# A change to a kernel

A Trainium2 kernel in raw Bass. Each change is traced through the code before it is run; then its result is given, and at the end why.

## The inputs

From the reference program:

~~~python
D_MODEL = 1024
BATCH = 1
SEQ = 512
DEPTH = 2
DEC_BATCH = 1
DEC_SEQ = 32
PAST_LEN = 256
CHUNK = 64
A_PAST_CHUNKS = 8
N_HEADS_A = 8
HEAD_DIM_A = 64
REL_MIN = -(CHUNK - 1)
REL_MAX = 2 * CHUNK
N_REL = REL_MAX - REL_MIN + 1
N_HEADS_B = 4
HEAD_K_B = 64
HEAD_V_B = 128
GATE_RANK = 16
GATE_NORM = 16.0
CONV_W = 31
D_FF = 4 * D_MODEL
N_AB_LAYERS = (DEPTH + 1) // 2
N_C_LAYERS = DEPTH // 2
EPS = 1e-6
WA = N_HEADS_A * HEAD_DIM_A
KB = N_HEADS_B * HEAD_K_B
VB = N_HEADS_B * HEAD_V_B
P_AB = 3 * WA + 2 * KB + 2 * VB + GATE_RANK
kernel_name = "chunk_band_gla_conformer_hybrid_step"
_drawn_inputs = setup_inputs
def setup_inputs(seed: int = 0) -> dict:
    key = jax.random.key(seed)
    ks = jax.random.split(key, 32)
    def nrm(k, shape, scale):
        return jax.random.normal(k, shape, jnp.float32) * scale
    la_len = min(A_PAST_CHUNKS * CHUNK, PAST_LEN)
    return {
        "x_prompt": nrm(ks[0], (BATCH, SEQ, D_MODEL), 1.0),
        "x_sample": nrm(ks[1], (DEC_BATCH, DEC_SEQ, D_MODEL), 1.0),
        "cache_a_k": nrm(ks[2], (N_AB_LAYERS, DEC_BATCH, la_len, N_HEADS_A, HEAD_DIM_A), 1.0),
        "cache_a_v": nrm(ks[3], (N_AB_LAYERS, DEC_BATCH, la_len, N_HEADS_A, HEAD_DIM_A), 1.0),
        "state_b": nrm(ks[4], (N_AB_LAYERS, DEC_BATCH, N_HEADS_B, HEAD_K_B, HEAD_V_B), 0.5),
        "cache_c": nrm(ks[5], (N_C_LAYERS, DEC_BATCH, CONV_W - 1, D_MODEL), 0.5),
        "norm_mix_g": 1.0 + nrm(ks[6], (DEPTH, D_MODEL), 0.02),
        "norm_ffn_g": 1.0 + nrm(ks[7], (DEPTH, D_MODEL), 0.02),
        "w_in_ab": nrm(ks[8], (N_AB_LAYERS, D_MODEL, P_AB), D_MODEL ** -0.5),
        "a_q_norm_g": 1.0 + nrm(ks[9], (N_AB_LAYERS, HEAD_DIM_A), 0.02),
        "a_k_norm_g": 1.0 + nrm(ks[10], (N_AB_LAYERS, HEAD_DIM_A), 0.02),
        "a_rel_bias": nrm(ks[11], (N_AB_LAYERS, N_HEADS_A, N_REL), 0.5),
        "b_gate_w_up": nrm(ks[12], (N_AB_LAYERS, GATE_RANK, KB), GATE_RANK ** -0.5),
        "b_gate_b": nrm(ks[13], (N_AB_LAYERS, KB), 0.1),
        "b_out_norm_g": 1.0 + nrm(ks[14], (N_AB_LAYERS, HEAD_V_B), 0.02),
        "w_out_ab": nrm(ks[15], (N_AB_LAYERS, D_MODEL, D_MODEL), D_MODEL ** -0.5),
        "c_w_pw1": nrm(ks[16], (N_C_LAYERS, D_MODEL, 2 * D_MODEL), D_MODEL ** -0.5),
        "c_b_pw1": nrm(ks[17], (N_C_LAYERS, 2 * D_MODEL), 0.02),
        "c_w_dw": nrm(ks[18], (N_C_LAYERS, CONV_W, D_MODEL), CONV_W ** -0.5),
        "c_b_dw": nrm(ks[19], (N_C_LAYERS, D_MODEL), 0.02),
        "c_ln_g": 1.0 + nrm(ks[20], (N_C_LAYERS, D_MODEL), 0.02),
        "c_ln_b": nrm(ks[21], (N_C_LAYERS, D_MODEL), 0.02),
        "c_w_pw2": nrm(ks[22], (N_C_LAYERS, D_MODEL, D_MODEL), D_MODEL ** -0.5),
        "c_b_pw2": nrm(ks[23], (N_C_LAYERS, D_MODEL), 0.02),
        "w_ffn_up": nrm(ks[24], (DEPTH, D_MODEL, D_FF), D_MODEL ** -0.5),
        "w_ffn_down": nrm(ks[25], (DEPTH, D_FF, D_MODEL), D_FF ** -0.5),
    }
def setup_inputs(seed=0):
    import zlib
    import numpy as np
    out = dict(_drawn_inputs(seed))
    spreads = {}
    factors = {'a_q_norm_g': 111.813,
     'b_out_norm_g': 16.531,
     'c_b_dw': 3.75,
     'c_ln_g': 141.157,
     'c_ln_b': 126.556,
     'c_b_pw2': 96.759,
     'norm_ffn_g': 5.043,
     'a_rel_bias': 4.889}
    for name, (base, spread) in spreads.items():
        noise = np.random.default_rng([zlib.crc32(name.encode()), seed]).standard_normal(out[name].shape)
        drawn = base * np.exp(spread * noise) if base else spread * noise
        out[name] = __import__('jax').numpy.asarray(drawn.astype(out[name].dtype))
    for name, factor in factors.items():
        out[name] = (out[name] * factor).astype(out[name].dtype)
    return out
~~~

## The kernel

This version passes the check below. Parts that the changes do not touch are left out, as marked.

~~~python
from contextlib import ExitStack
import concourse.bass as bass
from concourse import mybir
F32 = mybir.dt.float32
F32R = mybir.dt.float32r
ACT = mybir.ActivationFunctionType
ALU = mybir.AluOpType
AX = mybir.AxisListType
P = 128
D = 1024
KT = D // P
SEQ, DEC = 512, 32
TOK = SEQ + DEC
HALF = TOK // 2
TT = SEQ // P
NF = 4 * D // D
# ... lines 17 to 19 left out
PAST = 256
NREL = 192
RANK = 16
CONV = 31
PAD = CONV - 1
CW = SEQ + PAD + DEC + 2
# ... lines 26 to 29 left out
U_IN, U_OUT, U_FFN0 = 0, 12, 16
U_PW1 = U_FFN0 + 8 * NF
# ... lines 32 to 35 left out
X_MIX0, X_CAT, X_FFN0, X_MIX1, X_PW2, X_FFN1 = (8 * n for n in range(6))
V_MIX, V_FFN, V_B1, V_BDW, V_LNG, V_LNB, V_B2, V_GB, V_ON, V_QG, V_KG = 0, 16, 32, 48, 56, 64, 72, 80, 82, 83, 84
V_N = 85
T_Q, T_K, T_V, T_QB, T_KB, T_VB, T_GB = 0, 4, 8, 12, 14, 16, 20
N_PROJ = 24
def tile0(u):
    return 8 + 2 * u + (2 if u >= U_PW2 else 0)
def levels():
    return [64 >> n for n in range(7)]
def hybrid_kernel(nc, x_prompt, x_sample, cache_a_k, cache_a_v, state_b, cache_c, norm_mix_g, norm_ffn_g,
# ... lines 46 to 52 left out
    def sem(name):
        return ctx.enter_context(nc.semaphore(name))
    resid = sb(ctx, "resid", [P, KT, TOK])
# ... lines 56 to 70 left out
    vecs = sb(ctx, "vecs", [P, V_N])
# ... lines 72 to 81 left out
    sumsq = sb(ctx, "sumsq", [P, TOK])
    rstd = sb(ctx, "rstd", [P, CW])
    xn = sb(ctx, "xn", [P, 3, TOK])
    small = sb(ctx, "small", [P, 16])
    with ExitStack() as over:
        x_h = sb(over, "x_h", [P, KT, TOK], F32R)
        x_l = sb(over, "x_l", [P, KT, TOK], F32R)
        xf_h = sb(over, "xf_h", [P, KT, TOK], F32R)
        odd_h = sb(over, "odd_h", [P, KT, TOK], F32R)
        xf_l = sb(over, "xf_l", [P, KT, TOK], F32R)
# ... lines 92 to 107 left out
    with ExitStack() as over:
# ... lines 109 to 113 left out
        with ExitStack() as mix:
# ... lines 115 to 121 left out
            with ExitStack() as part:
                ck_rows = sb(part, "ck_rows", [P, 2, HA * DA])
                cv_rows = sb(part, "cv_rows", [P, 2, HA * DA])
                bias = sb(part, "bias", [P, 2, 512])
# ... lines 126 to 132 left out
        with ExitStack() as mix:
            glu = sb(mix, "glu", [P, KT, FW])
            cv = sb(mix, "cv", [P, KT, CW])
            sig = sb(mix, "sig", [P, 2, TOK])
# ... lines 137 to 141 left out
            ccn = sb(mix, "ccn", [PAD, 2, D])
        y_rows = sb(over, "y_rows", [P, 2, TT + 1, P])
        y_fin = sb(over, "y_fin", [P, 2, TOK])
    r_tok = xn[:, 0, :]
    gl_a, gl_b = xn[:, 0:2, :], xn[:, 2, :]
    lq, lone_q = (lq0, lq1), (sq[:, :, 0:TOK], lone_q1)
    ob_sqs = (sq[:, 0, 0:TOK], sq[:, 1, 0:TOK], xn[:, 1, :], xn[:, 2, :])
# ... lines 149 to 154 left out
    def slot(m):
        return ps[:, 2 * m:2 * m + 2, 0:HALF]
    def flat(m):
        return ps[:, 2 * m:2 * m + 2, :].rearrange("p a b -> p (a b)")
    def halves(ap):
        return ap.rearrange("p (a t) -> p a t", a=2)
    def sum_ps(n, w=HALF):
        return ps[:, 4 + 2 * n:6 + 2 * n, 0:w]
    def frames(c):
        return slice(c * P, c * P + (P if c < TT else DEC))
    def width(c):
        return P if c < TT else DEC
    x_landed = [sem(f"x_landed{c}") for c in range(TT + 1)]
    gains_landed, rows_landed = sem("gains_landed"), sem("rows_landed")
    late_landed = sem("late_landed")
    w_landed = [sem("w_landed0"), sem("w_landed1")]
    w_hi, w_lo = sem("w_hi"), sem("w_lo")
    consts = sem("consts")
    gains_T, gains_ready = sem("gains_T"), sem("gains_ready")
    r_ready = sem("r_ready")
    vec_T = sem("vec_T")
    vec_ready = sem("vec_ready")
    gemm_done = sem("gemm_done")
    slot_free = [sem("slot_free0"), sem("slot_free1")]
    sq_ready, sumsq_step, ms_ready, std_ready, rstd_ready = (sem(n) for n in (
        "sq_ready", "sumsq_step", "ms_ready", "std_ready", "rstd_ready"))
    xn_ready, xh_ready, xl_ready = sem("xn_ready"), sem("xh_ready"), sem("xl_ready")
    relu2_done, hidh_done, hidl_done = sem("relu2_done"), sem("hidh_done"), sem("hidl_done")
    wlr_hi, wlr_lo = sem("wlr_hi"), sem("wlr_lo")
    qk_sq_ready, qk_ms, qk_std, qk_norm = (sem(n) for n in ("qk_sq_ready", "qk_ms", "qk_std", "qk_norm"))
    rel_built, rel_stored, bias_landed, bias_ready = (sem(n) for n in (
        "rel_built", "rel_stored", "bias_landed", "bias_ready"))
    lr_done, lr_ready, gate_done, gate_abs, gate_min, gate_ln, bt_ready, eb_ready = (sem(n) for n in (
        "lr_done", "lr_ready", "gate_done", "gate_abs", "gate_min", "gate_ln", "bt_ready", "eb_ready"))
    rows_T = sem("rows_T")
    rows_out = [sem("rows_out_a"), sem("rows_out_v")]
    inverse_ready = sem("inverse_ready")
    silu_done, rows_made = sem("silu_done"), sem("rows_made")
    zeros_ready, lone_ready, lq1_ready, banks_zero, corners_ready = (sem(n) for n in (
        "zeros_ready", "lone_ready", "lq1_ready", "banks_zero", "corners_ready"))
    score_done, score_read, nmax_ready, exp_done, prob_ready, probT_done, probT_ready, o_done, o_copied = (
        sem(n) for n in ("score_done", "score_read", "nmax_ready", "exp_done", "prob_ready", "probT_done",
                         "probT_ready", "o_done", "o_copied"))
    lev_diff, lev_exp, lev_ready, kd_diff, kd_exp, kd_ready, kd_T, kd_rows_ready = (sem(n) for n in (
        "lev_diff", "lev_exp", "lev_ready", "kd_diff", "kd_exp", "kd_ready", "kd_T", "kd_rows_ready"))
    pairs_done, masked_done, pair_ready, kv_done, state_ready, ob_done, ob_ready = (sem(n) for n in (
        "pairs_done", "masked_done", "pair_ready", "kv_done", "state_ready", "ob_done", "ob_ready"))
    ob_sq, ob_gated, ob_ms, ob_std, ob_rstd, ob_spread, ob_cat = (sem(n) for n in (
        "ob_sq", "ob_gated", "ob_ms", "ob_std", "ob_rstd", "ob_spread", "ob_cat"))
    w_dw_hi, w_dw_lo, glu_hi, glu_lo, diag_ready, taps_done = (
        sem(n) for n in ("w_dw_hi", "w_dw_lo", "glu_hi", "glu_lo", "diag_ready", "taps_done"))
# ... lines 206 to 211 stand in the diff
    stored = sem("stored")
    def sum_flat(n):
        return ps[:, 4 + 2 * n:6 + 2 * n, :].rearrange("p a b -> p (a b)")
    def keys(n):
        return (n % 5 + 1) * P if n % 5 < TT else PAST + DEC
    def kd_bank(n):
        return 6 - 2 * n
# ... lines 219 to 231 left out
    def _(sp):
# ... lines 233 to 236 left out
        def load_parameters():
            for at, n, src in ((V_B1, 16, as_rows(c_b_pw1)), (V_BDW, 8, as_rows(c_b_dw)), (V_LNG, 8, as_rows(c_ln_g)),
                               (V_LNB, 8, as_rows(c_ln_b)), (V_B2, 8, as_rows(c_b_pw2)), (V_GB, 2, as_rows(b_gate_b)),
                               (V_ON, 1, b_out_norm_g)):
                sp.dma_start(vec_rows[at:at + n, :], src).then_inc(rows_landed, 16)
            for at, src in ((V_QG, a_q_norm_g), (V_KG, a_k_norm_g)):
                for b in range(2):
                    sp.dma_start(vec_rows[at:at + 1, b * DA:(b + 1) * DA], src).then_inc(rows_landed, 16)
# ... lines 245 to 250 left out
        def stream(u0, units, source, first=False):
            if first:
# ... lines 253 to 256 left out
            with sp.Fori(1 if first else 0, units // 2) as i:
                for s in range(2):
                    sp.wait_ge(w_lo, i * 2 + (u0 + s - 1))
                    sp.dma_start(w_raw[:, s], source(i * 2 + s)).then_inc(w_landed[s], 16)
        def columns(w, at=0):
            v = w_view(w)
            return lambda n: v[:, :, bass.ds(n * 256 + at, 256)]
        def ffn(layer, u0):
            for n, (way, c) in enumerate(FFN_ORDER):
                src = (columns(w_ffn_up[layer], c * D) if way == "up"
                       else columns(w_ffn_down[layer][c * D:(c + 1) * D, :]))
                stream(u0 + 4 * n, 4, src)
        stream(U_IN, 12, columns(w_in_ab[0]), first=True)
        sp.wait_ge(pairs_done, 10)
        stream(U_OUT, 4, columns(w_out_ab[0]))
        ffn(0, U_FFN0)
        stream(U_PW1, 8, columns(c_w_pw1[0]))
        stream(U_PW2, 4, columns(c_w_pw2[0]))
        ffn(1, U_FFN1)
# ... lines 276 to 284 left out
    def _(pool):
        steps = [0]
        def own(ins):
            ins.then_inc(p_step, 1)
            steps[0] += 1
            pool.wait_ge(p_step, steps[0])
# ... lines 291 to 297 left out
        own(pool.affine_select(out=ident[:], in_=ident[:], compare_op=ALU.not_equal, fill=1.0, base=0,
                               pattern=[[-1, P]], channel_multiplier=1))
# ... lines 300 to 313 left out
        def sum_squares(n, k, parity, first):
            pool.wait_ge(sq_ready, k + (8 * n + 1))
            if first:
                pool.tensor_copy(sumsq[:], sq[:, parity, 0:TOK]).then_inc(sumsq_step, 1)
            else:
                pool.wait_ge(sumsq_step, k + 8 * n)
                pool.tensor_tensor(sumsq[:], sumsq[:], sq[:, parity, 0:TOK], ALU.add).then_inc(sumsq_step, 1)
# ... lines 321 to 336 left out
        def load_bias(h):
            src = bass.AP(tensor=rel_dram.tensor, offset=h * P * 640 + P - 1, ap=[[640 - 1, P], [1, 512]])
            pool.dma_start(bias[:, h % 2, :], src).then_inc(bias_landed, 16)
            pool.wait_ge(bias_landed, 16 * (h + 1))
            pool.memset(bias[0:CHUNK, h % 2, 512 - CHUNK:512], NEG).then_inc(bias_ready, 1)
# ... lines 342 to 374 left out
        pool.wait_ge(gemm_done, tile0(U_PW1))
        pool.memset(glu[:, :, 0:PAD], 0.0).then_inc(glu_edges, 1)
        pool.tensor_copy(glu[:, :, PAD + SEQ:PAD + SEQ + PAD], cc_T[:]).then_inc(glu_edges, 1)
        pool.memset(glu[:, :, FW - 2:FW], 0.0).then_inc(glu_edges, 1)
        pool.wait_ge(slot_free[0], tile0(U_PW2) // 2)
        pool.wait_ge(slot_free[1], tile0(U_PW2) // 2)
# ... lines 381 to 385 left out
    def _(act):
        steps = [0]
        def own(ins):
            ins.then_inc(a_step, 1)
            steps[0] += 1
            act.wait_ge(a_step, steps[0])
        for at, src in ((V_MIX, norm_mix_g), (V_FFN, norm_ffn_g)):
            act.dma_start(vec_rows[at:at + 16, :], as_rows(src)).then_inc(gains_landed, 16)
        def split_hi(u, i, d):
            s = d % 2
            act.wait_ge(w_landed[s], i * 16 + 16 * (u // 2 + d // 2 + 1))
            if not (u == 0 and isinstance(i, int) and i == 0 and d < 2):
                act.wait_ge(gemm_done, i * 2 * 2 + (tile0(u + d - 2) + 2))
            act.activation(w_h[s][:], w_raw[:, s], ACT.Copy).then_inc(w_hi, 1)
        def phase(u0, units, evacuate, first=None):
            if first:
                for s in range(2):
                    split_hi(u0, 0, s + 1)
                    if s == 0:
                        first()
                    evacuate(0, s)
            with act.Fori(1 if first else 0, units // 2) as i:
                for s in range(2):
                    split_hi(u0, i, s + 1)
                    evacuate(i, s)
        def square(n, k, parity, ready, at):
            act.wait_ge(ready, at)
# ... lines 413 to 415 left out
        def resid_tile(k):
            return resid[:, k, :] if isinstance(k, int) else \
                resid[:, bass.ds(k, 1), :].rearrange("p o t -> p (o t)")
        def hi_gain(x0, xh, k, gain, ready, at):
            act.wait_ge(ready, at)
            act.activation(xh[:, k, :] if isinstance(k, int) else
                           xh[:, bass.ds(k, 1), :].rearrange("p o t -> p (o t)"), resid_tile(k), ACT.Copy,
                           scale=vecs[:, bass.ds(k + gain, 1)]).then_inc(xh_ready, 1)
        def frame_std(n):
            act.wait_ge(ms_ready, n + 1)
            act.activation(halves(sumsq[:]), sum_ps(0), ACT.Sqrt, bias=eps[:, 0:1]).then_inc(std_ready, 1)
        act.wait_ge(consts, 1)
        act.wait_ge(gains_ready, 1)
        for k in range(KT):
            hi_gain(0, x_h, k, V_MIX, slot_free[k % 2], k // 2 + 1)
            if k == 3:
                split_hi(0, 0, 0)
            square(0, k, k % 2, slot_free[k % 2], k // 2 + 1)
# ... lines 434 to 444 stand in the diff
                act.wait_ge(slot_free[m], i * 2 + (tile0(s) // 2 + 1))
                act.activation(qk_sq[:, bass.ds(t, 1), :], proj[:, bass.ds(t, 1), :], ACT.Square)\
                    .then_inc(qk_sq_ready, 1)
        def std_qk(i, s):
            act.wait_ge(qk_ms, i * 2 + (s + 1))
            act.wait_ge(qk_norm, i * 2 + (s + 2))
            act.activation(halves(sumsq[:]), sum_ps(s), ACT.Sqrt, bias=eps[:, 0:1]).then_inc(qk_std, 1)
        phase(0, 4, squares_qk, first=lambda: frame_std(0))
        phase(4, 6, std_qk)
# ... lines 454 to 456 left out
        for g in range(0, 17, 2):
            act.wait_ge(rows_T, g + 1)
            dst, src = rows_group(g)
            act.activation(dst, src, ACT.Copy).then_inc(rows_out[0], 1)
        def exp_scores(n):
# ... lines 462 to 464 left out
            act.activation(p, p, ACT.Exp, bias=small[0:M, 4 + b:5 + b], accum_out=small[0:M, 8 + b:9 + b])\
                .then_inc(exp_done, 1)
        def copy_probT(n):
# ... lines 468 to 472 left out
            ins = act.activation(prob_T[:, n % 2, 0:full], ps[:, 2 + n % 2, 0:full], ACT.Copy)
            if nk % P:
                ins = act.activation(prob_T[0:nk % P, n % 2, full:full + M], ps[0:nk % P, 2 + n % 2, full:full + M],
                                     ACT.Copy)
            ins.then_inc(probT_ready, 1)
        def copy_o(n):
# ... lines 479 to 481 left out
            act.activation(proj[b:b + DA, T_Q + h // 2, frames(c)], ps[b:b + DA, 4 + n % 2, 0:width(c)],
                           ACT.Copy).then_inc(o_copied, 1)
        def copy_lone_q(n):
            act.wait_ge(zeros_ready, 2 * (n + 1))
            for b in range(2):
                rows = slice(b * DKB, (b + 1) * DKB)
                ins = act.activation(lone_q[n][rows, b, :], proj[rows, T_QB + n, :], ACT.Copy)
            ins.then_inc(lone_ready, 1)
        def exp_decays(n):
            if n < 2:
                act.wait_ge(gate_done, n + 1)
                own(act.activation(halves(gl_a[:, n, :]), sum_ps(n), ACT.Abs, bias=vecs[:, V_GB + n:V_GB + n + 1]))
                act.activation(gl_a[:, n, :], gl_a[:, n, :], ACT.Exp, scale=-1.0).then_inc(gate_abs, 1)
            if n == 2:
                act.wait_ge(gate_abs, 2)
                act.activation(gl_a, gl_a, ACT.Ln, bias=1.0).then_inc(gate_ln, 1)
# ... lines 498 to 505 left out
            if 9 <= n < 23 and n % 2 == 1:
                l = (n - 9) // 2
                cols = slice(0, SEQ if l < 2 else TOK)
# ... lines 509 to 518 left out
        for n in range(2):
            act.wait_ge(kd_T, n + 1)
            src = kd_bank(n)
            act.activation(kd_rows[:, 0:TT, n * P:(n + 1) * P], ps[:, src, :].rearrange("p (c f) -> p c f", f=P),
                           ACT.Copy)
            act.activation(kd_rows[0:DEC, TT, n * P:(n + 1) * P], ps[0:DEC, src + 1, 0:P], ACT.Copy)\
# ... lines 525 to 529 left out
        def corners(d):
# ... lines 531 to 534 left out
            for n, w in enumerate(levels()[:3]):
                for j in range(0, M - w, 2 * w):
                    src = ps[j:j + w, n // 2, n % 2 * 256:n % 2 * 256 + 256].rearrange("p (b i) -> p b i", b=2)
                    ins = act.activation(masked[j:j + w, 6 * (d % 2), :, j + w:j + 2 * w], src[:, :, j + w:j + 2 * w],
                                         ACT.Copy, scale=DKB ** -0.5)
# ... lines 540 to 542 left out
        for m in range(20):
# ... lines 544 to 547 left out
            act.activation(proj[:, T_VB + h, frames(c)], ps[:, 4 + m % 2, 0:width(c)], ACT.Copy)\
# ... lines 549 to 558 left out
        for k in range(KT):
# ... lines 560 to 563 left out
            if k == 4:
                act.wait_ge(ob_ms, 1)
                act.activation(halves(rstd[:, 0:TOK]), sum_ps(0), ACT.Sqrt, bias=eps[:, 0:1])\
                    .then_inc(ob_std, 1)
            if k < 4:
                src = proj[:, T_Q + k, :]
            else:
# ... lines 571 to 583 stand in the diff
            base = 4 * 8 * layer + 8 * c
            def evacuate(i, s):
                for m in range(2):
                    act.wait_ge(slot_free[m], i * 2 + (tile0(u0 + s) // 2 + 1))
                    act.activation(relu2[:, m, :], relu[:, m, :], ACT.Square).then_inc(relu2_done, 1)
                    act.wait_ge(relu2_done, i * 4 + (base + 2 * s + m + 1))
                    act.activation(hid_h[c % 2][:, bass.ds(i * 4 + (2 * s + m), 1), :].rearrange("p o t -> p (o t)"),
                                   relu2[:, m, :], ACT.Copy).then_inc(hidh_done, 1)
            return evacuate
        def ffn(layer, u0, last):
            for n, (way, c) in enumerate(FFN_ORDER):
                u = u0 + 4 * n
                if way == "up":
                    phase(u, 4, hidden(layer, c, u), first=(lambda: frame_std(2 * layer + 1)) if c == 0 else None)
                elif c < NF - 1:
# ... lines 599 to 613 stand in the diff
            m = i * 2 + s
            for t in range(PE_TAPS):
                for part, w in ((diag_h, w_dw_h[:].bitcast(F32)), (diag_l, w_dw_l[:])):
                    w = w.rearrange("p k c -> p (k c)")
                    ins = act.activation(part[:, s, t, :], ident[:], ACT.Identity,
                                         scale=w[:, bass.ds(m * PE_TAPS + t, 1)])
            ins.then_inc(diag_ready, 1)
# ... lines 621 to 626 stand in the diff
                split_hi(U_PW1, i, s + 2)
                diagonals(i, s)
        gate(KT // 2 - 1, 0)
        split_hi(U_PW1, KT // 2 - 1, 2)
        diagonals(KT // 2 - 1, 0)
        act.wait_ge(taps_done, KT)
        diagonals(KT // 2 - 1, 1)
        gate(KT // 2 - 1, 1)
        act.wait_ge(taps_done, KT + 2)
        act.wait_ge(gemm_done, tile0(U_PW2) - 1)
        act.activation(ccn[:, 0, :], flat(0)[0:PAD, :], ACT.Copy).then_inc(slot_free[0], 1)
# ... lines 638 to 643 left out
        act.activation(rstd[:].rearrange("p (a t) -> p a t", a=2), sum_ps(1, CW // 2), ACT.Sqrt,
                       bias=eps[:, 0:1]).then_inc(cv_std, 1)
        for k in range(KT):
            act.wait_ge(cv_norm, k + 1)
            if k >= 3:
                act.wait_ge(xl_ready, X_PW2 + k - 2)
            for to, of in ((slice(0, SEQ), slice(0, SEQ)), (slice(SEQ, TOK), slice(SEQ + PAD, SEQ + PAD + DEC))):
                ins = act.activation(xn[:, k % 3, to], cv[:, k, of], ACT.Silu, scale=vecs[:, V_LNG + k:V_LNG + k + 1],
                                     bias=vecs[:, V_LNB + k:V_LNB + k + 1])
            ins.then_inc(cv_silu, 1)
            act.wait_ge(cv_silu, k + 1)
            act.activation(x_h[:, k, :], xn[:, k % 3, :], ACT.Copy).then_inc(xh_ready, 1)
        act.wait_ge(stored, 16 * 8)
        phase(U_PW2, 4, squares_of(3, U_PW2, V_FFN + 8))
        def y_out(u):
            for i in range(2):
                for s in range(2):
                    if u + 2 * i + s + 1 < U_END:
                        split_hi(u, i, s + 1)
                    for m in range(2):
# ... lines 664 to 668 left out
                        act.activation(y_rows[:, k % 2, 0:TT, :], b[:, 0:SEQ].rearrange("p (c f) -> p c f", f=P),
                                       ACT.Copy).then_inc(y_stage, 1)
                        act.activation(y_rows[0:DEC, k % 2, TT, :], b[0:DEC, 512:512 + P], ACT.Copy)\
                            .then_inc(y_stage, 1)
        ffn(1, U_FFN1, y_out)
    @block.tensor
    def _(pe):
        pe.wait_ge(gains_landed, 32)
        pe.wait_ge(consts, 1)
        pe.transpose(ps[:, 4, 0:V_B1], vec_rows[0:V_B1, :], ident[0:V_B1, 0:V_B1]).then_inc(gains_T, 1)
        for k in range(KT):
            if k >= 2:
                pe.wait_ge(slot_free[k % 2], k // 2)
# ... lines 682 to 687 left out
            ins.then_inc(gemm_done, 1)
# ... lines 689 to 693 left out
        for k in range(KT):
            ins = pe.transpose(ps[:, 6, k * PAD:(k + 1) * PAD], cc_rows[:, k * P:(k + 1) * P], ident[0:PAD, 0:PAD])
        ins.then_inc(vec_T, 1)
        def keep_clock(n, bank):
            any_bits = ones[:].bitcast(mybir.dt.bfloat16)
            for _ in range(n):
                pe.matmul(ps[:, bank, 0:2 * P], any_bits[:, 0:P], any_bits, start=True, stop=True)
# ... lines 701 to 704 left out
        def norm(n):
            pe.wait_ge(sumsq_step, 8 * (n + 1))
            mean_of(sum_ps(0), sumsq, mean_d).then_inc(ms_ready, 1)
        def tile(s, m, xh, xl, ready=None):
# ... lines 709 to 716 left out
            ins.then_inc(gemm_done, 1)
        def unit(u0, i, s, xh, xl, ready=None, between=None):
            pe.wait_ge(w_lo, i * 2 + (u0 + s + 1))
            for m in range(2):
                pe.wait_ge(slot_free[m], i * 2 + tile0(u0 + s) // 2)
# ... lines 722 to 724 left out
        def project(u0, units, xh, xl, x0=None, before=lambda i, s: None, after=lambda i, s: None, between=None):
            ready = None if x0 is None else (lambda k: pe.wait_ge(xl_ready, x0 + k + 1))
# ... lines 727 to 738 left out
        project(0, 4, x_h, x_l, X_MIX0, between=mean_square)
# ... lines 740 to 744 left out
        project(4, 8, x_h, x_l, before=qk_mean)
# ... lines 746 to 753 left out
        pe.wait_ge(slot_free[0], tile0(U_OUT) // 2)
        pe.wait_ge(slot_free[1], tile0(U_OUT) // 2)
# ... lines 756 to 876 left out
        keep_clock(8, 0)
# ... lines 878 to 888 left out
        keep_clock(36, 0)
        pe.wait_ge(ob_rstd, 1)
        for h in range(HB):
            if h >= 2:
                pe.wait_ge(ob_cat, h - 1)
            mean_of(sum_ps(1 - h % 2), rstd, pick_row[:, h, :]).then_inc(ob_spread, 1)
        project(U_OUT, 4, x_h, x_l, X_CAT)
        def ffn(layer, u0, x0, last):
            for n, (way, c) in enumerate(FFN_ORDER):
                u = u0 + 4 * n
                if way == "up":
                    if c == 0:
                        project(u, 4, xf_h, xf_l, x0, between=lambda: norm(2 * layer + 1))
                    else:
                        project(u, 4, xf_h, xf_l)
                    continue
                pe.wait_ge(hidl_done, 2 + 32 * layer + 8 * (c + 1))
                if c < NF - 1:
                    project(u, 4, hid_h[c % 2], hid_l[c % 2])
# ... lines 908 to 916 stand in the diff
            for m in range(2):
# ... lines 918 to 923 stand in the diff
            pe.wait_ge(glu_lo, m + 1)
            pe.wait_ge(conv_ready, m + 1)
            for t in range(PE_TAPS):
                for q, (a, b) in enumerate(((diag_h, glu_h), (diag_h, glu_l), (diag_l, glu_h))):
                    for c in range(2):
                        at = t + c * (CW // 2)
                        ins = pe.matmul(sum_ps(1, CW // 2)[:, c, :], a[:, s, t, :], b[:, s, at:at + CW // 2],
                                        start=(t == 0 and q == 0), stop=(t == PE_TAPS - 1 and q == 2))
            ins.then_inc(taps_done, 1)
        def add_mean(i, d, start=False, stop=False):
            pe.wait_ge(conv_ready, i * 2 + (d + 2))
            src = cv[:, bass.ds(i * 2 + d, 1), :].rearrange("p o t -> p (o t)")
# ... lines 936 to 944 left out
                gated(i, s + 1)
                add_taps(i, s)
                add_mean(i, s - 1)
        gated(KT // 2 - 1, 1)
        add_taps(KT // 2 - 1, 0)
        add_mean(KT // 2 - 1, -1)
        for n in range(2):
            pe.wait_ge(slot_free[n], tile0(U_PW2) // 2 - 1)
        for n in range(2):
            at = SEQ if n == 0 else SEQ + PAD + DEC
            for k in range(KT):
                ins = pe.transpose(flat(n)[0:PAD, k * P:(k + 1) * P], glu[:, k, at:at + PAD], ident[:])
            ins.then_inc(gemm_done, 1)
        add_taps(KT // 2 - 1, 1)
        add_mean(KT // 2 - 1, 0)
        add_mean(KT // 2 - 1, 1, stop=True).then_inc(cvmean, 1)
        pe.wait_ge(slot_free[0], tile0(U_PW2) // 2)
        for k in range(KT):
            keep_clock(8 if k == 0 else 2, 0)
            pe.wait_ge(cv_sq, k + 1)
            mean_of(sum_ps(1, CW // 2), sq[:, k % 2, :], mean_d, CW // 2, k == 0, k == KT - 1).then_inc(cv_var, 1)
        keep_clock(70, 0)
        project(U_PW2, 4, x_h, x_l, X_PW2)
        def last_down(u, h, l):
# ... lines 969 to 976 left out
            for i in range(2):
                for s in range(2):
                    pe.wait_ge(w_lo, u + 2 * i + s + 1)
                    for m in range(2):
                        k = 4 * i + 2 * s + m
                        pe.wait_ge(slot_free[m], tile0(u + 2 * i + s) // 2)
# ... lines 983 to 986 left out
        ffn(1, U_FFN1, X_FFN1, last_down)
    @block.vector
    def _(dve):
        steps = [0]
        def own(ins):
            ins.then_inc(v_step, 1)
            steps[0] += 1
            dve.wait_ge(v_step, steps[0])
# ... lines 995 to 999 left out
        dve.tensor_copy(vecs[:, 0:V_B1], ps[:, 4, 0:V_B1]).then_inc(gains_ready, 1)
# ... lines 1001 to 1005 left out
        def phase(u0, units, evacuate, first=None):
            if first:
                for s in range(2):
                    split_lo(u0, 0, s + 1)
                    if s == 0:
                        first()
                    evacuate(0, s)
            with dve.Fori(1 if first else 0, units // 2) as i:
                for s in range(2):
                    split_lo(u0, i, s + 1)
                    evacuate(i, s)
        def lo_gain(k, x0, xl, xh, gain):
            dve.wait_ge(xh_ready, k + (x0 + 1))
            r, l, h = at(resid, k), at(xl, k), at(xh, k).bitcast(F32)
            dve.scalar_tensor_tensor(out=l, in0=r, scalar=vecs[:, bass.ds(k + gain, 1)], in1=h,
                                     op0=ALU.mult, op1=ALU.subtract).then_inc(xl_ready, 1)
# ... lines 1022 to 1043 stand in the diff
            if k < KT:
                dve.wait_ge(gemm_done, k + 1)
                dve.tensor_copy(resid[:, k, :], flat(k % 2)[:, 0:TOK]).then_inc(slot_free[k % 2], 1)
            if k == 5:
                split_lo(0, 0, 0)
            if k:
                dve.wait_ge(slot_free[(k - 1) % 2], (k + 1) // 2)
                lo_gain(k - 1, X_MIX0, x_l, x_h, V_MIX)
        dve.wait_ge(vec_T, 1)
        own(dve.tensor_copy(vecs[:, V_B1:V_N], ps[:, 7, V_B1:V_N]))
        for k in range(4):
            dve.tensor_scalar(g_qk[:, k:k + 1], vecs[:, V_QG:V_QG + 1], DA ** -0.5, None, ALU.mult)
            dve.tensor_copy(g_qk[:, 4 + k:5 + k], vecs[:, V_KG:V_KG + 1])
# ... lines 1057 to 1059 left out
        dve.tensor_copy(cc_T[:].rearrange("p k c -> p (k c)"), ps[:, 6, 0:KT * PAD]).then_inc(vec_ready, 1)
# ... lines 1061 to 1070 left out
        def scaled(i, s, u0):
            for m in range(2):
                dve.wait_ge(gemm_done, i * 4 + (tile0(u0 + s) + m + 1))
                dve.tensor_tensor(halves(at(proj, i * 4 + (2 * (u0 + s) + m))), slot(m), halves(r_tok), ALU.mult)\
                    .then_inc(slot_free[m], 1)
        def evac_rest(i, s):
# ... lines 1077 to 1079 left out
            dve.reciprocal(rstd[:, 0:TOK], sumsq[:]).then_inc(rstd_ready, 1)
            dve.wait_ge(rstd_ready, t + 1)
            dve.scalar_tensor_tensor(out=at(proj, t), in0=at(proj, t), scalar=g_qk[:, bass.ds(t, 1)],
                                     in1=rstd[:, 0:TOK], op0=ALU.mult, op1=ALU.mult).then_inc(qk_norm, 1)
        phase(0, 4, lambda i, s: scaled(i, s, 0), first=lambda: frame_scale(0))
        phase(4, 6, evac_rest)
# ... lines 1086 to 1090 left out
        dve.tensor_tensor(halves(lr[:]), ps[0:RANK, 4:6, 0:HALF], halves(r_tok)[0:RANK], ALU.mult)\
# ... lines 1092 to 1096 left out
        def biased(n):
            h, c = n // 5, n % 5
            M, nk = width(c), keys(n)
            first = 512 - nk if c < TT else 384 - PAST
# ... lines 1101 to 1106 left out
            dve.tensor_tensor_reduce(prob[0:M, b, 0:nk], ps[0:M, n % 2, 0:nk], bias[0:M, h % 2, first:first + nk],
                                     1.0, -3.0e38, ALU.add, ALU.max, small[0:M, b:b + 1]).then_inc(score_read, 1)
        def negated_max(n):
            M, b = width(n % 5), n % 4
            dve.wait_ge(score_read, n + 1)
            dve.tensor_scalar(small[0:M, 4 + b:5 + b], small[0:M, b:b + 1], -1.0, None, ALU.mult)\
                .then_inc(nmax_ready, 1)
        def inverse_sum(n):
            M, b = width(n % 5), n % 4
            dve.wait_ge(exp_done, n + 1)
            dve.reciprocal(small[0:M, 12 + b:13 + b], small[0:M, 8 + b:9 + b]).then_inc(inverse_ready, 1)
        def normalised(n):
            M, nk, b = width(n % 5), keys(n), n % 4
            dve.wait_ge(inverse_ready, n + 1)
            dve.tensor_scalar(prob[0:M, b, 0:nk], prob[0:M, b, 0:nk], small[0:M, 12 + b:13 + b], None, ALU.mult)\
# ... lines 1122 to 1135 left out
        def prepare_gla(n):
            if 3 <= n < 5:
# ... lines 1138 to 1143 left out
                for c in range(TT + 1):
                    dve.tensor_tensor_scan(bt[:, g, frames(c)], ones[:, 0:width(c)], gl_b[:, frames(c)], 0.0,
                                           ALU.mult, ALU.add).then_inc(bt_ready, 1)
# ... lines 1147 to 1163 left out
            if 21 <= n < 23:
# ... lines 1165 to 1167 left out
                dve.scalar_tensor_tensor(out=qe[:, n - 21, :], in0=proj[:, T_QB + n - 21, :], scalar=DKB ** -0.5,
                                         in1=eb[:, n - 21, :], op0=ALU.mult, op1=ALU.mult).then_inc(kd_ready, 1)
# ... lines 1170 to 1191 left out
        def mask_pairs(d):
# ... lines 1193 to 1196 left out
            for half in (1, 0):
                ls = slice(3, 4) if half == 0 else slice(4, 8)
# ... lines 1199 to 1202 left out
                for b in range(2):
                    ins = dve.tensor_tensor(masked[0:M, ls.start - 2:ls.stop - 2, b, 0:M], src[:, :, b, :],
                                            masks[0:M, ls.start - 3:ls.stop - 3, 0:M], ALU.mult)
                ins.then_inc(masked_done, 1)
        def sum_levels(d):
# ... lines 1208 to 1212 left out
            first = d % 2
            dve.tensor_reduce(pair[0:M, d % 2, :, 0:M],
                              masked[0:M, first:first + 6, :, 0:M].rearrange("p l b i -> p b i l"),
                              AX.X, ALU.add).then_inc(pair_ready, 1)
        def new_state(m):
# ... lines 1218 to 1224 left out
            else:
                last = frames(c).stop - 1
                dve.scalar_tensor_tensor(out=st, in0=st, scalar=eb[b:b + DKB, h // 2, last:last + 1], in1=kv,
                                         op0=ALU.mult, op1=ALU.add).then_inc(state_ready, 1)
        def gated_ob(h):
# ... lines 1230 to 1232 left out
            dve.scalar_tensor_tensor(out=o, in0=o, scalar=vecs[:, V_ON:V_ON + 1], in1=proj[:, T_GB + h, :],
                                     op0=ALU.mult, op1=ALU.mult).then_inc(ob_gated, 1)
# ... lines 1235 to 1255 left out
        for k in range(4):
            lo(k, X_CAT, proj[:, T_Q + k, :])
        dve.wait_ge(ob_std, 1)
        dve.reciprocal(rstd[:, 0:TOK], rstd[:, 0:TOK]).then_inc(ob_rstd, 1)
        dve.wait_ge(ob_gated, HB)
        for h in range(HB + 1):
            if h < HB:
                dve.wait_ge(ob_spread, h + 1)
                o = halves(proj[:, T_VB + h, :])
# ... lines 1265 to 1271 stand in the diff
                    dve.wait_ge(gemm_done, i * 4 + (tile0(u0 + s) + m + 1))
                    r = halves(at(resid, k))
                    if bias_at is None:
                        dve.tensor_tensor(r, slot(m), r, ALU.add).then_inc(slot_free[m], 1)
                    else:
                        dve.scalar_tensor_tensor(out=r, in0=slot(m), scalar=vecs[:, bass.ds(k + bias_at, 1)], in1=r,
# ... lines 1278 to 1284 stand in the diff
            def evacuate(i, s):
                for m in range(2):
                    t = i * 4 + (2 * s + m)
                    dve.wait_ge(gemm_done, i * 4 + (tile0(u0 + s) + m + 1))
                    dve.wait_ge(hidl_done, t + base + 1)
                    dve.scalar_tensor_tensor(out=halves(relu[:, m, :]), in0=slot(m), scalar=0.0, in1=halves(r_tok),
                                             op0=ALU.max, op1=ALU.mult).then_inc(slot_free[m], 1)
                    dve.wait_ge(hidh_done, t + (base + 1))
                    dve.tensor_tensor(at(hid_l[c % 2], t), relu2[:, m, :], at(hid_h[c % 2], t).bitcast(F32),
                                      ALU.subtract).then_inc(hidl_done, 1)
            return evacuate
        def ffn(layer, u0, last):
            for n, (way, c) in enumerate(FFN_ORDER):
                u = u0 + 4 * n
                if way == "up":
                    phase(u, 4, hidden(layer, c, u), first=(lambda: frame_scale(2 * layer + 1)) if c == 0 else None)
                elif c < NF - 1:
                    phase(u, 4, add_resid(u))
# ... lines 1303 to 1325 stand in the diff
            for n, t in enumerate(taps):
                if n == 8 and not (isinstance(m, int) and m == KT - 1):
                    split_lo(U_PW1, i, s + 2)
                to = (y, odd)[n % 2]
                tap = w[:, bass.ds(m * CONV + t, 1)]
                src = u[:, t:t + CW]
                if n == 0:
                    ins = dve.tensor_scalar(y, src, tap, vecs[:, bass.ds(m + V_BDW, 1)], ALU.mult, ALU.add)
                elif n == 1:
                    dve.wait_ge(conv_ready, m + 1)
                    ins = dve.tensor_scalar(odd, src, tap, None, ALU.mult)
# ... lines 1337 to 1341 left out
                else:
                    dve.wait_ge(conv_step, m * (len(taps) + 1) + (n - 1))
                    ins = dve.scalar_tensor_tensor(out=to, in0=src, scalar=tap, in1=to, op0=ALU.mult, op1=ALU.add)
                ins.then_inc(conv_step, 1)
            dve.wait_ge(taps_done, m + 3)
            dve.wait_ge(conv_step, m * (len(taps) + 1) + len(taps))
            yh = y.rearrange("p (a t) -> p a t", a=2)
            dve.tensor_tensor(yh, sum_ps(1, CW // 2), yh, ALU.add).then_inc(conv_step, 1)
# ... lines 1350 to 1355 stand in the diff
        glu_conv(KT // 2 - 1, 0)
        glu_conv(KT // 2 - 1, 1)
        dve.wait_ge(cvmean, 1)
        for k in range(KT):
            y = cv[:, k, :].rearrange("p (a t) -> p a t", a=2)
            dve.scalar_tensor_tensor(out=y, in0=sum_ps(0, CW // 2), scalar=-1.0, in1=y, op0=ALU.mult, op1=ALU.add)\
                .then_inc(cv_centred, 1)
        dve.wait_ge(gemm_done, tile0(U_PW2))
        dve.tensor_copy(ccn[:, 1, :], flat(1)[0:PAD, :]).then_inc(slot_free[1], 1)
        dve.wait_ge(cv_std, 1)
        own(dve.reciprocal(rstd[:], rstd[:]))
        for k in range(KT + 1):
            if k < KT:
                dve.tensor_tensor(cv[:, k, :], cv[:, k, :], rstd[:], ALU.mult).then_inc(cv_norm, 1)
            if k >= 1:
                lo(k - 1, X_PW2, xn[:, (k - 1) % 3, :])
        dve.wait_ge(stored, 16 * 8)
        phase(U_PW2, 4, add_resid(U_PW2, V_B2, X_FFN1, V_FFN + 8))
        def y_out(u):
            for i in range(2):
                for s in range(2):
                    if u + 2 * i + s + 1 < U_END:
                        split_lo(u, i, s + 1)
                    for m in range(2):
                        k = 4 * i + 2 * s + m
                        dve.wait_ge(gemm_done, tile0(u + 2 * i + s) + m + 1)
                        if k >= 2:
                            dve.wait_ge(y_T, k - 1)
                        dve.tensor_tensor(halves(y_fin[:, k % 2, :]), slot(m), halves(resid[:, k, :]), ALU.add)\
                            .then_inc(y_ready, 1)
                        dve.wait_ge(y_ready, k + 1)
                        dve.engine_nop().then_inc(slot_free[m], 1)
        ffn(1, U_FFN1, y_out)
# ... lines 1389 to 1416 left out
~~~

## The check

Each version is built for the chip and then run in the instruction-level simulator with its race detector on. The run must end, and the outputs must be finite and agree with the reference within bounds. A version can fail by a data race, a semaphore race, a deadlock, NaN or inf, wrong values, a read of memory that it has not written, or a refusal by the build. The simulator fills memory that was never written with NaN and refuses most reads of bytes that still belong to an earlier tile.

## Change 1, to the kernel above

~~~diff
--- before.py
+++ after.py
@@ -206,6 +206,7 @@
     glu_edges, conv_step, conv_ready, cvmean, cv_centred, cv_sq, cv_var, cv_std, cv_norm, cv_silu = (
         sem(n) for n in ("glu_edges", "conv_step", "conv_ready", "cvmean", "cv_centred", "cv_sq",
                          "cv_var", "cv_std", "cv_norm", "cv_silu"))
+    sig_ready, u_ready = sem("sig_ready"), sem("u_ready")
     y_ready, y_T, y_stage = sem("y_ready"), sem("y_T"), sem("y_stage")
     y_stored = [sem("y_stored0"), sem("y_stored1")]
     a_step, v_step, p_step = sem("a_step"), sem("v_step"), sem("p_step")
@@ -434,11 +435,6 @@
         act.wait_ge(vec_ready, 1)
         act.activation(w_dw_h[:], w_dw[:, :, 0:PE_TAPS], ACT.Copy).then_inc(w_dw_hi, 1)
         act.activation(wlr_h[:, :, 0:RANK], wlr[:], ACT.Copy).then_inc(wlr_hi, 1)
-        def norm(n, x0):
-            frame_std(n)
-            for k in range(KT):
-                act.wait_ge(xn_ready, k + 1)
-                act.activation(x_h[:, k, :], xn[:, k % 3, :], ACT.Copy).then_inc(xh_ready, 1)
         def squares_qk(i, s):
             for m in range(2):
                 t = i * 4 + (2 * s + m)
@@ -571,13 +567,13 @@
                 act.wait_ge(ob_cat, k - 3)
                 src = proj[:, T_VB + k - 4, :]
             act.activation(x_h[:, k, :], src, ACT.Copy).then_inc(xh_ready, 1)
-        def squares_of(n, u0, gain=None):
+        def squares_of(n, u0, gain=None, xh=xf_h):
             def evacuate(i, s):
                 for m in range(2):
                     k, at = i * 4 + (2 * s + m), i * 2 + (tile0(u0 + s) // 2 + 1)
                     square(n, k, m, slot_free[m], at)
                     if gain is not None:
-                        hi_gain(n, xf_h, k, gain, slot_free[m], at)
+                        hi_gain(n, xh, k, gain, slot_free[m], at)
             return evacuate
         phase(U_OUT, 4, squares_of(1, U_OUT, V_FFN))
         def hidden(layer, c, u0):
@@ -599,15 +595,14 @@
                     phase(u, 4, lambda i, s: None)
                 else:
                     last(u)
-        ffn(0, U_FFN0, lambda u: phase(u, 4, squares_of(2, u)))
-        norm(2, X_MIX1)
+        ffn(0, U_FFN0, lambda u: phase(u, 4, squares_of(2, u, V_MIX + 8, x_h)))
         def gate(i, s):
             m = i * 2 + s
-            act.wait_ge(gemm_done, i * 4 + (tile0(U_PW1 + s) + 1))
-            act.activation(halves(sig[:, s, :]), slot(0), ACT.Sigmoid,
-                           bias=vecs[:, bass.ds(i * 2 + (V_B1 + 8 + s), 1)]).then_inc(slot_free[0], 1)
+            act.wait_ge(slot_free[0], m + (tile0(U_PW1) // 2 + 1))
+            act.activation(sig[:, s, :], sig[:, s, :], ACT.Sigmoid,
+                           bias=vecs[:, bass.ds(i * 2 + (V_B1 + 8 + s), 1)]).then_inc(sig_ready, 1)
             act.wait_ge(taps_done, m + 1)
-            act.wait_ge(slot_free[1], m + (tile0(U_PW1) // 2 + 1))
+            act.wait_ge(u_ready, m + 1)
             act.activation(glu_h[:, s, :], glu[:, bass.ds(m, 1), :].rearrange("p o t -> p (o t)"), ACT.Copy)\
                 .then_inc(glu_hi, 1)
         def diagonals(i, s):
@@ -621,6 +616,7 @@
         act.wait_ge(w_dw_lo, 1)
         act.wait_ge(glu_edges, 3)
         split_hi(U_PW1, 0, 1)
+        frame_std(2)
         with act.Fori(0, KT // 2 - 1) as i:
             for s in range(2):
                 gate(i, s)
@@ -908,9 +904,6 @@
                 else:
                     last(u, hid_h[c % 2], hid_l[c % 2])
         ffn(0, U_FFN0, X_FFN0, lambda u, h, l: project(u, 4, h, l))
-        keep_clock(28, 6)
-        norm(2)
-        keep_clock(60, 6)
         def gated(i, d):
             s = d % 2
             pe.wait_ge(w_lo, i * 2 + (U_PW1 + d + 1))
@@ -918,6 +911,8 @@
                 pe.wait_ge(slot_free[m], i * 2 + tile0(U_PW1 + d) // 2)
                 first = isinstance(i, int) and i + d + m == 0
                 tile(s, m, x_h, x_l, (lambda k: pe.wait_ge(xl_ready, X_MIX1 + k + 1)) if first else None)
+                if first:
+                    norm(2)
         def add_taps(i, d):
             m, s = i * 2 + d, d % 2
             pe.wait_ge(diag_ready, m + 1)
@@ -1022,22 +1017,10 @@
         def frame_scale(n):
             dve.wait_ge(std_ready, n + 1)
             dve.reciprocal(r_tok, sumsq[:]).then_inc(r_ready, 1)
-            dve.wait_ge(r_ready, (n + 3) // 2)
+            dve.wait_ge(r_ready, n + 1)
         def lo(k, x0, src):
             dve.wait_ge(xh_ready, x0 + k + 1)
             dve.tensor_tensor(x_l[:, k, :], src, x_h[:, k, :].bitcast(F32), ALU.subtract).then_inc(xl_ready, 1)
-        def norm(n, x0, gain):
-            dve.wait_ge(std_ready, n + 1)
-            own(dve.reciprocal(rstd[:, 0:TOK], sumsq[:]))
-            for k in range(KT + 1):
-                if k < KT:
-                    if k >= 3:
-                        dve.wait_ge(xl_ready, x0 + k - 2)
-                    dve.scalar_tensor_tensor(out=xn[:, k % 3, :], in0=resid[:, k, :],
-                                             scalar=vecs[:, gain + k:gain + k + 1], in1=rstd[:, 0:TOK],
-                                             op0=ALU.mult, op1=ALU.mult).then_inc(xn_ready, 1)
-                if k >= 1:
-                    lo(k - 1, x0, xn[:, (k - 1) % 3, :])
         def at(tensor, t):
             return tensor[:, t, :] if isinstance(t, int) else tensor[:, bass.ds(t, 1), :].rearrange("p o t -> p (o t)")
         for k in range(KT + 1):
@@ -1265,7 +1248,7 @@
                 dve.tensor_tensor(o, sum_ps(1 - h % 2), o, ALU.mult).then_inc(ob_cat, 1)
             if h >= 1:
                 lo(h + 3, X_CAT, proj[:, T_VB + h - 1, :])
-        def add_resid(u0, bias_at=None, x0=None, gain=None):
+        def add_resid(u0, bias_at=None, x0=None, gain=None, xl=xf_l, xh=xf_h):
             def evacuate(i, s):
                 for m in range(2):
                     k = i * 4 + (2 * s + m)
@@ -1278,7 +1261,7 @@
                                                  op0=ALU.add, op1=ALU.add).then_inc(slot_free[m], 1)
                 if gain is not None:
                     for m in range(2):
-                        lo_gain(i * 4 + (2 * s + m), x0, xf_l, xf_h, gain)
+                        lo_gain(i * 4 + (2 * s + m), x0, xl, xh, gain)
             return evacuate
         def hidden(layer, c, u0):
             base = 32 * layer + 8 * c
@@ -1303,23 +1286,29 @@
                 else:
                     last(u)
         phase(U_OUT, 4, add_resid(U_OUT, None, X_FFN0, V_FFN))
-        ffn(0, U_FFN0, lambda u: phase(u, 4, add_resid(u)))
-        norm(2, X_MIX1, V_MIX + 8)
+        ffn(0, U_FFN0, lambda u: phase(u, 4, add_resid(u, None, X_MIX1, V_MIX + 8, x_l, x_h)))
         dve.wait_ge(glu_edges, 3)
         def glu_conv(i, s):
             m = i * 2 + s
-            dve.wait_ge(slot_free[0], m + (tile0(U_PW1) // 2 + 1))
+            dve.wait_ge(gemm_done, i * 4 + (tile0(U_PW1 + s) + 1))
+            dve.tensor_tensor(halves(sig[:, s, :]), slot(0), halves(r_tok), ALU.mult).then_inc(slot_free[0], 1)
             dve.wait_ge(gemm_done, i * 4 + (tile0(U_PW1 + s) + 2))
             u = at(glu, m)
             for to, ps_part, frames_ in ((PAD, ps[:, 2, 0:HALF], slice(0, HALF)),
                                          (PAD + HALF, ps[:, 3, 0:SEQ - HALF], slice(HALF, SEQ)),
                                          (2 * PAD + SEQ, ps[:, 3, SEQ - HALF:HALF], slice(SEQ, TOK))):
                 n = frames_.stop - frames_.start
-                ins = dve.scalar_tensor_tensor(out=u[:, to:to + n], in0=ps_part,
+                ins = dve.tensor_tensor(u[:, to:to + n], ps_part, r_tok[:, frames_], ALU.mult)
+            ins.then_inc(slot_free[1], 1)
+            dve.wait_ge(slot_free[1], m + (tile0(U_PW1) // 2 + 1))
+            dve.wait_ge(sig_ready, m + 1)
+            for to, frames_ in ((PAD, slice(0, SEQ)), (2 * PAD + SEQ, slice(SEQ, TOK))):
+                n = frames_.stop - frames_.start
+                ins = dve.scalar_tensor_tensor(out=u[:, to:to + n], in0=u[:, to:to + n],
                                                scalar=vecs[:, bass.ds(m + V_B1, 1)], in1=sig[:, s, frames_],
                                                op0=ALU.add, op1=ALU.mult)
-            ins.then_inc(slot_free[1], 1)
-            dve.wait_ge(slot_free[1], m + (tile0(U_PW1) // 2 + 1))
+            ins.then_inc(u_ready, 1)
+            dve.wait_ge(u_ready, m + 1)
             y, odd = at(cv, m), rstd[:]
             w = w_dw[:].rearrange("p k c -> p (k c)")
             taps = range(PE_TAPS, CONV)
@@ -1350,6 +1339,7 @@
             dve.wait_ge(conv_step, m * (len(taps) + 1) + (len(taps) + 1))
             dve.tensor_tensor(y, y, odd, ALU.add).then_inc(conv_ready, 1)
         split_lo(U_PW1, 0, 1)
+        frame_scale(2)
         with dve.Fori(0, KT // 2 - 1) as i:
             for s in range(2):
                 glu_conv(i, s)
~~~

### Trace

1. The diff in order.
 - New semaphores `sig_ready` and `u_ready`.
 - Act loses `norm(n, x0)`. `squares_of` gains an `xh` argument, and the last FFN0 down phase writes `x_h` with gain `V_MIX + 8`.
 - Act `gate` works on `sig` in place, waits `slot_free[0]`, increments `sig_ready`, then waits `u_ready`. `frame_std(2)` moves behind `split_hi(U_PW1, 0, 1)`.
 - PE loses two `keep_clock` calls on bank 6, and `norm(2)` moves behind the first `gated` tile.
 - DVE: the `r_ready` wait becomes `n + 1`, `norm` goes, and `add_resid` gains `xl` and `xh`.
 - DVE `glu_conv` evacuates slot 0 to `sig` and slot 1 to `glu`, scaled by `r_tok`. It increments both `slot_free`s, then does the bias and sigmoid product in place and increments `u_ready`. `frame_scale(2)` comes before the loop.

2. Counts for the gained x. `X_MIX1` = 24. Act `hi_gain` raises `xh_ready` from 24 to 32, and `lo_gain` waits `k + 25`, so it meets the right k. PE waits `xl_ready` at 24+k+1 inside the first tile only, and its second tile follows in program order. `V_MIX + 8` is row 8 of the 16 `norm_mix_g` rows, which is layer 1. `vecs` was filled long before.

3. Can writing `x_h` and `x_l` in the last down phase hit operands still being read? That phase reads `hid_h[1]` and `hid_l[1]`. Their definitions are in lines left out, so whether they alias `x_h` or `x_l` cannot be told. The name `odd_h` points to a separate odd buffer. No fault is shown by the printed lines.

4. The norm chain. PE's first tile is followed by `norm(2)`, which waits `sumsq_step` 24 and raises `ms_ready` to 3. Act's `frame_std(2)` waits `ms_ready` 3 and raises `std_ready` to 3, and DVE's `frame_scale(2)` waits 3. Before it, Act needs `gemm_done` tile0(47)+2 = 104 in `split_hi`, already reached, and `glu_edges` 3, which needs only 104. No cycle forms. `r_ready` now gets increments for n = 0, 1, 2, 3, so `n + 1` gives 1, 2, 3, 4, each exact.

5. Does `r_tok` survive? It is `xn[:, 0, :]`. `glu_conv` uses `rstd` as `odd`, a different tensor. Act's Silu writes `xn[:, 0]` only after `cv_norm` 1, which DVE issues after its last `glu_conv`. Banks 4 and 5 hold the mean for `frame_std(2)`. The later `add_mean` waits for `conv_ready`; the increments that DVE makes in this loop come after `std_ready`. Lines 936 to 944 do not show its start in full.

6. `sig`, trip m = 0. U_PW1 = 48, tile0 = 104, half is 52. DVE waits `gemm_done` 105, writes `sig[:, 0]`, and raises `slot_free[0]` to 53. Act waits 53, applies the Sigmoid and raises `sig_ready` to 1. DVE waits 1 and reads. At m = 2 DVE rewrites `sig[:, 0]`, having waited `sig_ready` 1 and `u_ready` 1. Act's earlier write and DVE's own read are both closed.

7. `glu`, trip m = 0. DVE's three `tensor_tensor` writes end with `slot_free[1]` to 53, and DVE waits on that before the in-place product. The last instruction's completion covers the earlier ones on the strict FIFO that the Trainium skill's PSUM page states for VectorE. Act's `glu_h` copy waits `u_ready` 1, so it gets final data. PE's `add_taps` waits `glu_lo`, the split remainder, whose maker is in a part left out.

8. Deadlock in the tail? Act does `gate(3, 0)`, `split_hi`, `diagonals(3, 0)`, then waits `taps_done` 8. DVE m = 6 waits `taps_done` 9. That makes two increments ahead of the tap count, so 8 means taps through m = 5, which earlier trips finish. Gate m = 7 then waits `slot_free[0]` 60, which DVE raises on its own before it waits `sig_ready` 8. No cycle.

9. `slot_free[1]` used to be raised by the last `scalar_tensor_tensor` into `glu`, so its count also meant "glu tile m is final". Who else relied on that meaning? After `add_mean(KT // 2 - 1, -1)` PE runs `for n in range(2): pe.wait_ge(slot_free[n], tile0(U_PW2) // 2 - 1)`, then `pe.transpose(flat(n)[0:PAD, k * P:(k + 1) * P], glu[:, k, at:at + PAD], ident[:])` for k = 0..7. U_PW2 = 56, tile0 = 8 + 112 + 2 = 122, and the wait value is 60 = 52 + 8. Both semaphores reach 60 in DVE's m = 7 trip.

10. That trip by hand. DVE scales slot 0 into `sig[:, 1]` and `slot_free[0]` becomes 60. It scales slot 1 into `glu[:, 7]`, and `slot_free[1]` becomes 60. It then waits `sig_ready` 8, and only then writes `u[:, 30:542]` and `u[:, 572:604]` with bias added and multiplied by `sig`. PE is released at 60, before those writes. For n = 0, `at` = 512, columns 512..541 of `glu[:, 7]`. For n = 1, `at` = 512+30+32 = 574, columns 574..603. Both ranges lie inside the columns the product still has to write.

11. Does another PE wait close it? Before the transposes PE has `gated(3, 1)`, which needs unit 6's slots. `add_taps(3, 0)` needs `glu_lo` 7 and `conv_ready` 7, and `add_mean(3, -1)` needs `conv_ready` 7. None concerns m = 7's product. `add_taps(3, 1)`, with `glu_lo` 8, comes after the transposes. No PE line waits `u_ready`. The k = 0..6 tiles are covered by `slot_free[0]` 60, raised after DVE waited out the m = 6 product. Only k = 7 is open.

12. The other order is open too: DVE's write waits for `sig_ready` 8 and `slot_free[1]` 60, never for the transposes' `gemm_done`. PE's read and DVE's write of `glu[:, 7]` are unordered both ways. If PE goes first, the transposed cache rows also hold unfinished values for channels 896..1023, but the race is met first.

13. Weighing: the x aliasing is unseen and the counts agree, while the missing order on `glu[:, 7]` holds on every schedule. The forecast is that the race detector reports PE's transpose against DVE's in-place product.

Verdict before the run: it fails with a data race (chance of passing: 4 in 100).

### Result

The version failed with a data race.

~~~text
RaceCondition: Single-core race (core 0)
WRITE(glu) without proper synchronization with prior op READ(glu) which is PE instruction #6516, but this WRITE is only synchronized with PE instructions through #6506.
Prior Instruction I-7974 :  PE Matmult out=[dt.float32@ps_set+896:[[4096, 30], [1, 128]]] in=[dt.float32@ident_set:[[128, 128], [1, 128]], dt.float32@glu_set+4754:[[4848, 128], [1, 30]]] start_tensor_calc=True stop_tensor_calc=True is_transpose=True tile_size=(128, 32) tile_position=(0, 0)  update:S[gemm_done]++1
Current Instruction I-13132 : DVE TensorScalarPtr wait:S[sig_ready]>=8 out=[dt.float32@glu_set+4272:[[4848, 128], [1, 512]]] in=[dt.float32@glu_set+4272:[[4848, 128], [1, 512]], dt.float32@vecs_set+39:[[85, 128], [1, 1]], dt.float32@sig_set+544:[[1088, 128], [1, 512]]] op0=AluOpType.add reverse0=False op1=AluOpType.mult reverse1=False apply_transpose=False is_tensor_scalar_addr=False is_scalar_tensor_tensor=True is_tensor_tensor_scan=False negate_second_output=False 
~~~

## Trying a fix

Steps 9 to 12 found it. PE's `READ(glu)` #6516 is a `glu[:, 7]` transpose; DVE's I-13132, waiting `sig_ready` 8, is the in-place write. The transposes must wait for `u_ready` `KT`; no other printed reader relies on `slot_free[1]` for finished `glu`.

~~~diff
--- before.py
+++ after.py
@@ -946,4 +946,5 @@
         for n in range(2):
             pe.wait_ge(slot_free[n], tile0(U_PW2) // 2 - 1)
+        pe.wait_ge(u_ready, KT)
         for n in range(2):
             at = SEQ if n == 0 else SEQ + PAD + DEC
~~~

`u_ready` reaches 8 only when the last product into `glu[:, 7]` completes, so the transposes read final columns. The new risk is a cycle: DVE's m = 6 trip needs `taps_done` 9 and `conv_ready` 7, both available before this wait, and Act's last gate needs only `taps_done` 8. DVE asks for `taps_done` 10 after raising `u_ready`. A second fault hidden in the tail or second FFN remains possible, but the counts printed there agree. Chance of passing: 89 in 100.

The patched version passed the check.

The run confirms that a wait for `u_ready` 8 clears the race and the tail still ends; the patched version was not run on a chip. The patch cures the fault. Act's last gate needs more than `taps_done` 8: before it raises `sig_ready` 8 it also waits for `slot_free[0]` 60. DVE raises that from PE's `gated(3, 1)` tile, which comes before the new wait, so this closes no cycle. The maker of `glu_lo`, which PE's `add_taps(3, 0)` also waits for, is in lines left out; that it does not depend on the new wait rests on the run. The patch holds back all 16 transposes, as the kernel before the change did, although step 11 leaves only k = 7 open. By the printed waits, one wait just before the first group's k = 7 transpose would cover both groups, since `u_ready` stays at 8; no run tested that.

## Why change 1 failed

The changed code puts `slot_free[1]` on the last scaling `tensor_tensor`. Its increment vouches for that instruction and for what is ordered before it, here the earlier instructions of the in-order VectorE queue, and not for the in-place product that follows. The Trainium skill's overview says engines are independent and synchronise only through semaphores. Before the change, the `scalar_tensor_tensor` that finished the tile carried `slot_free[1]`, so PE's wait covered it. A chip could transpose values lacking bias and gate; not run.

The trace in hindsight. The forecast was right, and by the real cause. Steps 9 to 12 decided it, and they hold.

Step 3 left possible aliasing of `x_h` and `x_l` with the hidden buffers open, because the definitions are left out. Steps 5 and 7 also touched left-out lines. The patched version passes without altering any of these, which settles them for the simulator only.

To carry over. When one evacuating instruction is split into a scaling write and a later in-place finish, list every wait on the semaphore it carried, and check for each whether it needs the freed PSUM slot or the finished SBUF data.
